# Start position of the even layer's attention heads in the static step schedule

A Trainium2 kernel in raw Bass, reviewed for correctness before it was run.

## The reference

~~~python
import math
import jax, jax.numpy as jnp
from jax import lax
import numpy as np
D_MODEL = 1024
BATCH = 1
SEQ = 256
DEPTH = 2
A_WIDTH = D_MODEL // 2
A_GROUPS = 4
A_GROUP_CH = A_WIDTH // A_GROUPS
A_CHUNK = 128
B_HEAD_DIM = 64
B_HEADS = (D_MODEL // 2) // B_HEAD_DIM
B_WIDTH = B_HEADS * B_HEAD_DIM
MOBA_BLOCK = 256
MOBA_TOPK = 3
MOBA_Q_CHUNK = 8
C_HEAD_DIM = 64
C_HEADS = D_MODEL // C_HEAD_DIM
C_WIDTH = C_HEADS * C_HEAD_DIM
DILATED_CONFIGS = ((128, 1), (512, 4), (2048, 16))
DIL_BLOCK = 128
EVEN_IN = 3 * A_WIDTH + 4 * B_WIDTH
EVEN_MIX = A_WIDTH + B_WIDTH
ODD_IN = 4 * C_WIDTH
N_EVEN = (DEPTH + 1) // 2
N_ODD = DEPTH // 2
NORM_EPS = 1e-6
kernel_name = "hybrid_gmlp_moba_dilated_trunk"
def rms_norm(x, g):
    xf = x.astype(jnp.float32)
    y = xf * lax.rsqrt(jnp.mean(xf * xf, axis=-1, keepdims=True) + NORM_EPS)
    return (y * g.astype(jnp.float32)).astype(x.dtype)
def layer_norm(x, g, b):
    xf = x.astype(jnp.float32)
    mu = jnp.mean(xf, axis=-1, keepdims=True)
    xc = xf - mu
    y = xc * lax.rsqrt(jnp.mean(xc * xc, axis=-1, keepdims=True) + NORM_EPS)
    return (y * g.astype(jnp.float32) + b.astype(jnp.float32)).astype(x.dtype)
def chunked_gmlp(u, v, ln_g, ln_b, w_s, b_s):
    Bn, S, _ = u.shape
    u = jax.nn.gelu(u)
    v = layer_norm(jax.nn.gelu(v), ln_g, ln_b)
    vc = v.reshape(Bn, S // A_CHUNK, A_CHUNK, A_GROUPS, A_GROUP_CH)
    w = jnp.tril(w_s).astype(v.dtype)
    mixed = jnp.einsum('gts,bnsgc->bntgc', w, vc) + b_s.T.astype(v.dtype)[None, None, :, :, None]
    return u * mixed.reshape(Bn, S, A_WIDTH)
def moba_attention(q, k, v):
    Bn, S, H, dh = q.shape
    Sp = -(-S // MOBA_BLOCK) * MOBA_BLOCK
    pad = ((0, 0), (0, Sp - S), (0, 0), (0, 0))
    q, k, v = [jnp.pad(t, pad).transpose(0, 2, 1, 3) for t in (q, k, v)]
    nb = Sp // MOBA_BLOCK
    topk = min(MOBA_TOPK, nb)
    scale = dh ** -0.5
    kb = k.reshape(Bn, H, nb, MOBA_BLOCK, dh)
    vb = v.reshape(Bn, H, nb, MOBA_BLOCK, dh)
    k_mean = jnp.mean(kb.astype(jnp.float32), axis=3)
    gate = jnp.einsum('bhsd,bhnd->bhsn', q.astype(jnp.float32), k_mean)
    pos = jnp.arange(Sp)
    past = jnp.arange(nb)[None, :] < (pos // MOBA_BLOCK)[:, None]
    gate = jnp.where(past[None, None], gate, -jnp.inf)
    top_val, top_idx = lax.top_k(gate, topk)
    sel_valid = jnp.isfinite(top_val)
    flat_idx = (jnp.arange(Bn)[:, None, None, None] * H
                + jnp.arange(H)[None, :, None, None]) * nb + top_idx
    kb_flat = kb.reshape(Bn * H * nb, MOBA_BLOCK, dh)
    vb_flat = vb.reshape(Bn * H * nb, MOBA_BLOCK, dh)
    Tq = MOBA_Q_CHUNK
    n_q = Sp // Tq
    q_ch = q.reshape(Bn, H, n_q, Tq, dh).transpose(2, 0, 1, 3, 4)
    idx_ch = flat_idx.reshape(Bn, H, n_q, Tq, topk).transpose(2, 0, 1, 3, 4)
    val_ch = sel_valid.reshape(Bn, H, n_q, Tq, topk).transpose(2, 0, 1, 3, 4)
    n_sel = topk * MOBA_BLOCK
    def step(args):
        qc, ic, vc_, c = args
        blk = (c * Tq) // MOBA_BLOCK
        k_sel = jnp.take(kb_flat, ic, axis=0)
        v_sel = jnp.take(vb_flat, ic, axis=0)
        k_own = lax.dynamic_slice_in_dim(k, blk * MOBA_BLOCK, MOBA_BLOCK, axis=2)
        v_own = lax.dynamic_slice_in_dim(v, blk * MOBA_BLOCK, MOBA_BLOCK, axis=2)
        l_sel = jnp.einsum('bhqd,bhqnkd->bhqnk', qc, k_sel).astype(jnp.float32) * scale
        l_sel = jnp.where(vc_[..., None], l_sel, -jnp.inf).reshape(Bn, H, Tq, n_sel)
        l_own = jnp.einsum('bhqd,bhkd->bhqk', qc, k_own).astype(jnp.float32) * scale
        qpos = c * Tq + jnp.arange(Tq)
        kpos = blk * MOBA_BLOCK + jnp.arange(MOBA_BLOCK)
        l_own = jnp.where((kpos[None, :] <= qpos[:, None])[None, None], l_own, -jnp.inf)
        p = jax.nn.softmax(jnp.concatenate([l_sel, l_own], axis=-1), axis=-1)
        p_sel = p[..., :n_sel].reshape(Bn, H, Tq, topk, MOBA_BLOCK).astype(v.dtype)
        p_own = p[..., n_sel:].astype(v.dtype)
        return (jnp.einsum('bhqnk,bhqnkd->bhqd', p_sel, v_sel)
                + jnp.einsum('bhqk,bhkd->bhqd', p_own, v_own))
    out = lax.map(step, (q_ch, idx_ch, val_ch, jnp.arange(n_q)))
    out = out.transpose(1, 0, 3, 2, 4).reshape(Bn, Sp, H, dh)
    return out[:, :S]
def dilated_window_attention(q, k, v, window, dil):
    Bn, S, H, dh = q.shape
    n_back = window // dil
    L = DIL_BLOCK
    span = dil * L
    Sp = -(-S // span) * span
    M = Sp // dil
    nb = M // L
    def to_blocks(t):
        t = jnp.pad(t, ((0, 0), (0, Sp - S), (0, 0), (0, 0)))
        return t.reshape(Bn, M, dil, H, dh).transpose(0, 2, 1, 3, 4).reshape(Bn, dil, nb, L, H, dh)
    def with_prev(t):
        prev = jnp.pad(t, ((0, 0), (0, 0), (1, 0), (0, 0), (0, 0), (0, 0)))[:, :, :-1]
        return jnp.concatenate([prev, t], axis=3)
    qb, kb, vb = to_blocks(q), to_blocks(k), to_blocks(v)
    kc, vc = with_prev(kb), with_prev(vb)
    logits = jnp.einsum('brnihd,brnjhd->brnhij', qb, kc).astype(jnp.float32) * (dh ** -0.5)
    i = jnp.arange(L)[:, None]
    j = jnp.arange(2 * L)[None, :]
    rel = L + i - j
    band = (rel >= 0) & (rel <= n_back)
    valid = band[None] & ((jnp.arange(nb)[:, None, None] > 0) | (j >= L)[None])
    logits = jnp.where(valid[None, None, :, None], logits, -jnp.inf)
    m = jnp.max(logits, axis=-1, keepdims=True)
    p = jnp.exp(logits - m)
    den = jnp.sum(p, axis=-1)
    o = jnp.einsum('brnhij,brnjhd->brnihd', p.astype(v.dtype), vc).astype(jnp.float32)
    o = o / den.transpose(0, 1, 2, 4, 3)[..., None]
    lse = (m[..., 0] + jnp.log(den)).transpose(0, 1, 2, 4, 3)
    o = o.reshape(Bn, dil, M, H, dh).transpose(0, 2, 1, 3, 4).reshape(Bn, Sp, H, dh)[:, :S]
    lse = lse.reshape(Bn, dil, M, H).transpose(0, 2, 1, 3).reshape(Bn, Sp, H)[:, :S]
    return o, lse
def dilated_mixture(q, k, v):
    outs, lses = [], []
    for window, dil in DILATED_CONFIGS:
        o, l = dilated_window_attention(q, k, v, window, dil)
        outs.append(o)
        lses.append(l)
    wts = jax.nn.softmax(jnp.stack(lses, axis=0), axis=0)
    y = jnp.einsum('gbsh,gbshd->bshd', wts, jnp.stack(outs, axis=0))
    return y.astype(q.dtype)
def even_layer(hn, w_in, w_out, ln_g, ln_b, w_s, b_s):
    Bn, S, _ = hn.shape
    z = hn @ w_in
    cuts = [A_WIDTH, 2 * A_WIDTH, 3 * A_WIDTH, 3 * A_WIDTH + B_WIDTH,
            3 * A_WIDTH + 2 * B_WIDTH, 3 * A_WIDTH + 3 * B_WIDTH]
    u, v, g_a, q, k, vv, g_b = jnp.split(z, cuts, axis=-1)
    y_a = chunked_gmlp(u, v, ln_g, ln_b, w_s, b_s) * jax.nn.silu(g_a)
    hs = (Bn, S, B_HEADS, B_HEAD_DIM)
    y_b = moba_attention(q.reshape(hs), k.reshape(hs), vv.reshape(hs)).reshape(Bn, S, B_WIDTH)
    y_b = y_b * jax.nn.silu(g_b)
    return jnp.concatenate([y_a, y_b], axis=-1) @ w_out
def odd_layer(hn, w_in, w_out):
    Bn, S, _ = hn.shape
    z = hn @ w_in
    q, k, v, g = jnp.split(z, [C_WIDTH, 2 * C_WIDTH, 3 * C_WIDTH], axis=-1)
    hs = (Bn, S, C_HEADS, C_HEAD_DIM)
    y = dilated_mixture(q.reshape(hs), k.reshape(hs), v.reshape(hs)).reshape(Bn, S, C_WIDTH)
    return (y * jax.nn.silu(g)) @ w_out
def setup_inputs(seed: int = 0) -> dict:
    key = jax.random.key(seed)
    ks = jax.random.split(key, 11)
    f32 = jnp.float32
    nrm = jax.random.normal
    return {
        "x": nrm(ks[0], (BATCH, SEQ, D_MODEL), f32),
        "norm_g": 1.0 + 0.05 * nrm(ks[1], (DEPTH, D_MODEL), f32),
        "final_norm_g": 1.0 + 0.05 * nrm(ks[2], (D_MODEL,), f32),
        "ab_w_in": nrm(ks[3], (N_EVEN, D_MODEL, EVEN_IN), f32) * D_MODEL ** -0.5,
        "ab_w_out": nrm(ks[4], (N_EVEN, EVEN_MIX, D_MODEL), f32) * EVEN_MIX ** -0.5,
        "gmlp_ln_g": 1.0 + 0.05 * nrm(ks[5], (N_EVEN, A_WIDTH), f32),
        "gmlp_ln_b": 0.02 * nrm(ks[6], (N_EVEN, A_WIDTH), f32),
        "gmlp_w_s": nrm(ks[7], (N_EVEN, A_GROUPS, A_CHUNK, A_CHUNK), f32) * A_CHUNK ** -0.5,
        "gmlp_b_s": 1.0 + 0.1 * nrm(ks[8], (N_EVEN, A_GROUPS, A_CHUNK), f32),
        "c_w_in": nrm(ks[9], (N_ODD, D_MODEL, ODD_IN), f32) * D_MODEL ** -0.5,
        "c_w_out": nrm(ks[10], (N_ODD, C_WIDTH, D_MODEL), f32) * C_WIDTH ** -0.5,
    }
def reference(x, norm_g, final_norm_g, ab_w_in, ab_w_out, gmlp_ln_g, gmlp_ln_b,
              gmlp_w_s, gmlp_b_s, c_w_in, c_w_out):
    h = x
    for layer in range(DEPTH):
        idx = layer // 2
        hn = rms_norm(h, norm_g[layer])
        if layer % 2 == 0:
            h = h + even_layer(hn, ab_w_in[idx], ab_w_out[idx], gmlp_ln_g[idx],
                               gmlp_ln_b[idx], gmlp_w_s[idx], gmlp_b_s[idx])
        else:
            h = h + odd_layer(hn, c_w_in[idx], c_w_out[idx])
    return rms_norm(h, final_norm_g)
_drawn_inputs = setup_inputs
def setup_inputs(seed=0):
    import zlib
    import numpy as np
    out = dict(_drawn_inputs(seed))
    spreads = {}
    factors = {'gmlp_ln_g': 6.24, 'gmlp_ln_b': 23.588, 'gmlp_b_s': 3.219}
    for name, (base, spread) in spreads.items():
        noise = np.random.default_rng([zlib.crc32(name.encode()), seed]).standard_normal(out[name].shape)
        drawn = base * np.exp(spread * noise) if base else spread * noise
        out[name] = __import__('jax').numpy.asarray(drawn.astype(out[name].dtype))
    for name, factor in factors.items():
        out[name] = (out[name] * factor).astype(out[name].dtype)
    return out
~~~

## The kernel before

This version passed the check below.

Parts that the change does not touch are left out, as marked.

~~~python
import math
from contextlib import ExitStack
import concourse.bass as bass
from concourse import mybir
from concourse.alu_op_type import AluOpType as ALU
P = 128
SEQ = 256
TILES = SEQ // P
D = 1024
CHUNKS = D // P
BLOCK = 512
HALF_CHUNKS = CHUNKS // 2
HEAD = 64
EVEN_HEADS = 8
ODD_HEADS = 16
GROUPS = 4
EPS = 1e-6
SCALE = HEAD ** -0.5
MASKED = -1e30
GELU_C = math.sqrt(2.0 / math.pi)
GELU_A = 0.044715
RAW_SLOTS = 3
SPLIT_SLOTS = 9
SOON, AHEAD, RATE, MOST_TURNS, LAG = 3, 12, 1.3, 2.0, 1
def plan():
    halves, groups, items = [], [], []
    def whole(matrix, column, kind, place):
        g = len(groups)
        groups.append((kind, place))
        for part in range(2):
            h = len(halves)
            halves.append((matrix, part * HALF_CHUNKS, column))
            items.extend((g, h, q, None) for q in range(2))
    def output(matrix, parts):
        g = len(groups)
        groups.extend([("residual", 0), ("residual", 1)])
        for part in parts:
            h = len(halves)
            halves.extend((matrix, part * HALF_CHUNKS, c * BLOCK) for c in range(2))
            for tile in range(TILES):
                items.extend((g + tile, h + c, q, c) for c in range(2) for q in range(2))
    u, v, ga, q, k, vv, gb = (i * BLOCK for i in range(7))
    groups.extend([("value_half", 0), ("value_half", 1)])
    halves.extend(("even_in", part * HALF_CHUNKS, vv) for part in range(2))
    for tile in range(TILES):
        items.extend((tile, i, q_, 0) for i in range(2) for q_ in range(2))
    whole("even_in", q, "query", 0)
    whole("even_in", k, "key", 0)
    whole("even_in", v, "gelu", 1)
    whole("even_in", gb, "gate", 1)
    whole("even_in", u, "gelu", 0)
    whole("even_in", ga, "gate", 0)
    output("even_out", (1, 0))
    g, h = len(groups), len(halves)
    groups.extend([("value_tile", 0), ("value_tile", 1)])
    halves.extend(("odd_in", part * HALF_CHUNKS, 2 * D + c * BLOCK) for c in range(2) for part in range(2))
    for tile in range(TILES):
        items.extend((g + tile, h + i, q, i // 2) for i in range(4) for q in range(2))
    for c in range(2):
        whole("odd_in", c * BLOCK, "query", c)
        whole("odd_in", D + c * BLOCK, "key", c)
    for c in range(2):
        whole("odd_in", 3 * D + c * BLOCK, "gate", c)
    output("odd_out", (0, 1))
    return halves, groups, items
HALVES, GROUPS_OF_BANKS, ITEMS = plan()
LAST_ITEM_OF_GROUP = {item[0]: n for n, item in enumerate(ITEMS)}
LAST_ITEM_OF_QUARTER = {2 * item[1] + item[2]: n for n, item in enumerate(ITEMS)}
VALUE_KINDS = ("value_half", "value_tile")
SPLIT_KINDS = ("query", "key")
def steps():
    out, split = [("hidden", 0), ("round", 0), ("rest", 0), ("first_scale", 1)], 1
    first_item = {}
    for n, item in enumerate(ITEMS):
        first_item.setdefault(item[0], n)
    extra = {}
    def at(position, *what):
        extra.setdefault(position, []).extend(what)
    def heads(first_position, numbers, pace):
        for n, head in enumerate(numbers):
            p = first_position + pace(n)
            at(p, ("scores", head))
            at(p + 3, ("transpose", head))
            if head % 2:
                at(p + 5, ("values", head // 2))
    at(6, ("hidden", 1))
    even_attention = 2 * first_item[4]
    at(even_attention - 8, ("ws", 0))
    heads(even_attention + 1, range(EVEN_HEADS), lambda n: 2 * n)
    at(2 * first_item[2] + 4, ("windows", 0))
    behind_v = 2 * first_item[5]
    at(behind_v, ("gelu_inner", 4))
    at(behind_v + 1, ("gelu_outer", 4))
    at(behind_v + 3, ("layer_norm", 0))
    at(behind_v + 5, ("layer_norm", 1))
    behind_gb = 2 * first_item[6]
    at(behind_gb + 1, ("mix", 0))
    at(behind_gb + 2, ("mix", 1))
    at(behind_gb + 4, ("gating", 0))
    for i in range(4):
        at(behind_gb + 5 + i, ("y_chunk", i))
    behind_u = 2 * first_item[7]
    at(behind_u, ("gelu_inner", 6))
    at(behind_u + 1, ("gelu_outer", 6))
    at(behind_u + 3, ("mix_u", 0))
    at(behind_u + 5, ("mix_u", 1))
    out_even = 2 * first_item[8]
    at(out_even + 4, ("gating", 1))
    for i in range(4):
        at(out_even + 7 + 2 * i, ("y_chunk", 4 + i))
    v_odd = 2 * first_item[10]
    at(v_odd - 12, ("residual", 0, 0))
    at(v_odd - 8, ("residual", 0, 1), ("scale", 0))
    at(v_odd - 3, ("hidden", 2))
    at(v_odd - 2, ("residual", 1, 0))
    at(v_odd, ("residual", 1, 1), ("scale", 1))
    at(v_odd + 12, ("hidden", 3))
    odd_attention = 2 * first_item[14] + 1
    heads(odd_attention, range(EVEN_HEADS, EVEN_HEADS + 8), lambda n: 2 * n)
    heads(2 * first_item[16] + 1, range(EVEN_HEADS + 8, EVEN_HEADS + 16), lambda n: n + n // 2)
    g0 = 2 * first_item[17]
    at(g0 + 1, ("gating", 2))
    for i in range(4):
        at(g0 + 2 + 2 * i, ("y_chunk", 8 + i))
    out_odd = 2 * first_item[18]
    at(out_odd + 3, ("gating", 3))
    for i in range(4):
        at(out_odd + 7 + 2 * i, ("y_chunk", 12 + i))
    end = 2 * len(ITEMS)
    at(end - 12, ("residual", 2, 0))
    at(end - 8, ("residual", 2, 1), ("scale", 2))
    at(end - 4, ("residual", 3, 0))
    first_use = {}
    for n, item in enumerate(ITEMS):
        first_use.setdefault(2 * item[1] + item[2], n)
    freed, turns, rounded = {}, 0.0, []
    for n, item in enumerate(ITEMS):
        turns = min(turns + (RATE if item[3] is None else RATE / 2), MOST_TURNS)
        for half in range(2):
            while half == 0 and split < 2 * len(HALVES):
                soon = first_use[split] <= n + SOON
                before = split - SPLIT_SLOTS
                if before >= 0 and freed.get(before, n) > n - (1 if soon else 2):
                    break
                if not soon and (turns < 1.0 or first_use[split] > n + AHEAD):
                    break
                out.append(("round", split))
                rounded.append(split)
                split += 1
                turns = max(turns - 1.0, -1.0)
            while rounded and (len(rounded) > LAG or first_use[rounded[0]] <= n + 1):
                out.append(("rest", rounded.pop(0)))
            out.extend(extra.pop(2 * n + half, ()))
            out.append(("product", n, half))
        if LAST_ITEM_OF_QUARTER[2 * item[1] + item[2]] == n:
            freed[2 * item[1] + item[2]] = n
        g = item[0]
        if LAST_ITEM_OF_GROUP[g] == n and GROUPS_OF_BANKS[g][0] not in ("gelu", "residual"):
            out.append(("evacuate", g))
    assert not extra, extra
    out.extend([("residual", 3, 1), ("scale", 3)])
    return out
def count_of_kind(kinds, group):
    return sum(k in kinds for k, _ in GROUPS_OF_BANKS[: group + 1])
def build(nc, x, norm_g, final_norm_g, ab_w_in, ab_w_out, gmlp_ln_g, gmlp_ln_b, gmlp_w_s, gmlp_b_s,
          c_w_in, c_w_out, out):
    fp32 = mybir.dt.float32
    fp32r = mybir.dt.float32r
    int32 = mybir.dt.int32
    ACT = mybir.ActivationFunctionType
    matrices = {"even_in": ab_w_in[0], "even_out": ab_w_out[0], "odd_in": c_w_in[0], "odd_out": c_w_out[0]}
    order = steps()
    x_tiles = x[0].rearrange("(t p) c -> t p c", p=P)
    out_tiles = out[0].rearrange("(t p) c -> t p c", p=P)
    N_HEADS = EVEN_HEADS + ODD_HEADS
    ctx = ExitStack()
    with ctx:
        def sb(name, shape, dtype=fp32):
            return ctx.enter_context(nc.sbuf_tensor(name, shape, dtype))
        def sem(name):
            return ctx.enter_context(nc.semaphore(name))
        ctx.enter_context(nc.allow_non_contiguous_dma(reason="a bias of 512 numbers, once"))
        w_raw = sb("w_raw", [P, RAW_SLOTS, HALF_CHUNKS, BLOCK])
        w_hi = sb("w_hi", [P, SPLIT_SLOTS, HALF_CHUNKS // 2, BLOCK], fp32r)
        w_lo = sb("w_lo", [P, SPLIT_SLOTS, HALF_CHUNKS // 2, BLOCK], fp32r)
        h = sb("h", [P, TILES, D])
        hn = sb("hn", [P, TILES, D])
        hnT_hi = sb("hnT_hi", [P, CHUNKS, SEQ], fp32r)
        hnT_lo = sb("hnT_lo", [P, CHUNKS, SEQ], fp32r)
        yT_hi = sb("yT_hi", [P, CHUNKS, SEQ], fp32r)
        yT_lo = sb("yT_lo", [P, CHUNKS, SEQ], fp32r)
        q_own = sb("q_own", [P, 2 * HALF_CHUNKS, SEQ], fp32r)
        k_own = sb("k_own", [P, 2 * HALF_CHUNKS, SEQ], fp32r)
        k_low = sb("k_low", [P, 2, HALF_CHUNKS, SEQ], fp32r)
        v = sb("v", [P, TILES, D])
        gate = sb("gate", [P, 2, TILES, BLOCK])
        y = sb("y", [P, TILES, D])
        tanh = sb("tanh", [P, TILES, BLOCK])
        probs = sb("probs", [P, 2, 3 * P])
        probsT = sb("probsT", [P, 2, 3 * P])
        least = sb("least", [P, N_HEADS, 2])
        den = sb("den", [P, N_HEADS, 2])
        rden = sb("rden", [P, N_HEADS, 2])
        mask_even = sb("mask_even", [P, 2 * P])
        mask_odd = sb("mask_odd", [P, 2 * P])
        ident = sb("ident", [P, P])
        bias_s = sb("bias_s", [P, GROUPS])
        sumsq = sb("sumsq", [P, 6, 2])
        rstd = sb("rstd", [P, 8])
        power = sb("power", [P, 1])
        moments = sb("moments", [P, TILES, nc.vector.BN_STATS_DIM])
        meanvar = sb("meanvar", [P, TILES, nc.vector.BN_AGGR_DIM])
        gain = gate[:, 0, :, :].rearrange("p a b -> p (a b)")
        ws = tanh[:, 0, :].rearrange("p (b s) -> p b s", s=P)
        wsT = hn[:, 0, 0:BLOCK].rearrange("p (b t) -> p b t", t=P)
        q_stack = (yT_hi, yT_hi, q_own)
        k_twice = (yT_lo, yT_lo, k_own)
        k_rest = (k_low[:, 0], k_low[:, 0], k_low[:, 1])
        ln_g, ln_b = v[:, 0, BLOCK:D], v[:, 1, BLOCK:D]
        rel = probs[:, :, 0:P].bitcast(int32)
        rel4 = gate[:, 0, 0, 0:2 * P].bitcast(int32)
        rel16 = gate[:, 0, 0, 2 * P:4 * P].bitcast(int32)
        rel_i = gate[:, 1, 0, 0:2 * P].bitcast(int32)
        n_held = gate[:, 1, 1, 0:2 * P]
        part_a = gate[:, 0, 1, 0:2 * P]
        part_b = gate[:, 0, 1, 2 * P:4 * P]
        in_window = gate[:, 1, 1, 2 * P:4 * P]
        banks = [ctx.enter_context(nc.psum_tensor(f"products{i}", [P, BLOCK], fp32)) for i in range(4)]
        score_banks = [ctx.enter_context(nc.psum_tensor(f"scores{i}", [P, BLOCK], fp32)) for i in range(2)]
        turn_bank = ctx.enter_context(nc.psum_tensor("turned", [P, BLOCK], fp32))
        value_bank = ctx.enter_context(nc.psum_tensor("attended", [P, BLOCK], fp32))
        free_half = value_bank[:, 2 * P:4 * P]
        w_loaded = [sem(f"w_loaded{i}") for i in range(RAW_SLOTS)]
        x_loaded = [sem(f"x_loaded{i}") for i in range(TILES)]
        gain_loaded = [sem(f"gain_loaded{i}") for i in range(3)]
        ws_loaded, ln_loaded, bias_loaded = sem("ws_loaded"), sem("ln_loaded"), sem("bias_loaded")
        stored = sem("stored")
        hi_ready, lo_ready = sem("hi_ready"), sem("lo_ready")
        products_done = sem("products_done")
        act_emptied, dve_emptied = sem("act_emptied"), sem("dve_emptied")
        heads_high, keys_twice, heads_low = sem("heads_high"), sem("keys_twice"), sem("heads_low")
        const_pool, const_dve = sem("const_pool"), sem("const_dve")
        iota_ready, mask_count = sem("iota_ready"), sem("mask_count")
        mask_built = sem("mask_built")
        ws_masked, ws_turned, wsT_ready = sem("ws_masked"), sem("ws_turned"), sem("wsT_ready")
        squares_dve = sem("squares_dve")
        squares, sum_sq, mean_sq, rstd_ready = sem("squares"), sem("sum_sq"), sem("mean_sq"), sem("rstd_ready")
        with_gain, final_act = sem("with_gain"), sem("final_act")
        first_gain, first_scaled = sem("first_gain"), sem("first_scaled")
        w_first, table = sem("w_first"), sem("table")
        added, scaled = sem("added"), sem("scaled")
        hidden_turned, hidden_hi, hidden_ready = sem("hidden_turned"), sem("hidden_hi"), sem("hidden_ready")
        scores_done, masked, probs_ready = sem("scores_done"), sem("masked"), sem("probs_ready")
        probs_turned, probsT_ready = sem("probs_turned"), sem("probsT_ready")
        values_done, inverted, attended = sem("values_done"), sem("inverted"), sem("attended")
        squared, inner_ready = sem("squared"), sem("inner_ready")
        tanh_ready = sem("tanh_ready")
        stats, stats2, centred, v_normed = sem("stats"), sem("stats2"), sem("centred"), sem("v_normed")
        ln_plus = sem("ln_plus")
        mix_done, mixed = sem("mix_done"), sem("mixed")
        gated = sem("gated")
        y_turned, y_hi, y_lo = sem("y_turned"), sem("y_hi"), sem("y_lo")
        def pair(group):
            return banks[2 * (group % 2)], banks[2 * (group % 2) + 1]
        def wait_emptied(engine, group):
            if GROUPS_OF_BANKS[group][0] in VALUE_KINDS:
                engine.wait_ge(act_emptied, count_of_kind(VALUE_KINDS, group))
            elif GROUPS_OF_BANKS[group][0] in SPLIT_KINDS:
                engine.wait_ge(heads_low, 2 * count_of_kind(SPLIT_KINDS, group))
            elif GROUPS_OF_BANKS[group][0] == "residual":
                engine.wait_ge(added, 2 * count_of_kind(("residual",), group))
            else:
                engine.wait_ge(dve_emptied, count_of_kind(("gate", "gelu"), group))
        def dve_emptied_before(group):
            return count_of_kind(("gate", "gelu"), group - 1)
        def tanh_writes_before(group):
            return TILES * dve_emptied_before(group)
        def value_column(head):
            return HEAD * (head if head < EVEN_HEADS else head - EVEN_HEADS)
        def rows_of(side):
            return slice(side * HEAD, (side + 1) * HEAD)
        def set_of_heads(group):
            return count_of_kind(SPLIT_KINDS, group - 1) // 2
        def heads_of(bank, side):
            return slice(4 * bank + side, 4 * bank + side + 3, 2)
        def y_place(n):
            chunk = (4, 5, 6, 7, 0, 1, 2, 3)[n] if n < CHUNKS else n - CHUNKS
            alone = n in range(8, 12)
            return chunk, (free_half if n % 2 == 0 or alone else turn_bank[:, 0:2 * P]), alone
# ... lines 290 to 477 left out
        def _(dve):
# ... lines 479 to 530 left out
            for step in order:
# ... lines 532 to 600 left out
                elif what == "gating":
                    for t in range(TILES):
# ... lines 603 to 608 left out
                        else:
                            c = {0: 1, 2: 0, 3: 1}[n]
                            dve.wait_ge(attended, {0: EVEN_HEADS, 2: EVEN_HEADS + 8, 3: N_HEADS}[n] // 2)
                            dve.wait_ge(dve_emptied, dve_emptied_before({0: 5, 2: 16, 3: 17}[n]) + 1)
                            cols = slice((c if n else 1) * BLOCK, (c + 1 if n else 2) * BLOCK)
                            last = nc.vector.tensor_tensor(y[:, t, cols], y[:, t, cols], gate[:, c, t, :], ALU.mult)
                    last.then_inc(gated, 1)
                elif what == "scores":
                    mask = mask_even if n < EVEN_HEADS else mask_odd
                    dve.wait_ge(scores_done, n + 1)
                    if n == 0:
                        dve.wait_ge(const_pool, 2)
                    if n == EVEN_HEADS:
                        dve.wait_ge(mask_built, 2)
                    if n >= 2:
# ... lines 624 to 629 left out
                elif what == "values":
                    pair_of = slice(2 * n, 2 * n + 2)
                    dve.wait_ge(values_done, n + 1)
                    chain(nc.vector.reciprocal(rden[:, pair_of, :], den[:, pair_of, :]), inverted, n + 1)
                    column = value_column(2 * n) + (BLOCK if n < EVEN_HEADS // 2 else 0)
                    nc.vector.tensor_tensor(
                        y[:, :, column:column + 2 * HEAD].rearrange("p t (a d) -> p a t d", a=2),
# ... lines 637 to 659 left out
        def _(pe):
# ... lines 661 to 675 left out
            for step in order:
# ... lines 677 to 727 left out
                elif what == "scores":
                    heads_set, i = n // 8, n % 8
                    if n in (0, EVEN_HEADS):
                        pe.wait_ge(act_emptied, TILES if n == 0 else 2 * TILES)
                    if i % 4 == 0:
# ... lines 733 to 769 left out
                elif what == "mix":
                    pe.wait_ge(wsT_ready, 1)
                    pe.wait_ge(v_normed, n + 1)
                    pe.wait_ge(masked, EVEN_HEADS)
                    for g in range(GROUPS):
                        cols = slice(BLOCK + g * P, BLOCK + (g + 1) * P)
# ... lines 776 to 778 left out
                elif what == "y_chunk":
# ... lines 780 to 788 left out
                    if n % 4 == 1:
                        pe.wait_ge(probsT_ready, {1: EVEN_HEADS, 5: EVEN_HEADS, 9: EVEN_HEADS, 13: N_HEADS}[n])
                    for t in range(TILES):
                        last = turn(place[:, t * P:(t + 1) * P], y[:, t, chunk * P:(chunk + 1) * P])
# ... lines 793 to 802 left out
_NAMES = ("x", "norm_g", "final_norm_g", "ab_w_in", "ab_w_out", "gmlp_ln_g", "gmlp_ln_b", "gmlp_w_s", "gmlp_b_s",
          "c_w_in", "c_w_out")
def kernel(**inputs):
# ... lines 806 to 810 left out
    for name in _NAMES:
        a = np.ascontiguousarray(inputs[name])
        arrays[f"in_{name}"] = a
        args.append(nc.dram_tensor(f"in_{name}", a.shape, mybir.dt.from_np(a.dtype), kind="ExternalInput").ap())
    out = nc.dram_tensor("out_0", (1, SEQ, D), mybir.dt.float32, kind="ExternalOutput").ap()
# ... lines 816 to 819 left out
~~~

## The change

The schedule from `steps()` interleaves attention work with the projection products at numbered half-item positions. This version starts the eight even-layer heads two positions later, at `even_attention + 3`. The query and key groups then have one more product item in which to be evacuated and split before the first scores need them. The pace of two positions per head and the offsets among scores, transpose and values stay as they were.

~~~diff
--- before.py
+++ after.py
@@ -85,9 +85,9 @@
                 at(p + 5, ("values", head // 2))
     at(6, ("hidden", 1))
     even_attention = 2 * first_item[4]
     at(even_attention - 8, ("ws", 0))
-    heads(even_attention + 1, range(EVEN_HEADS), lambda n: 2 * n)
+    heads(even_attention + 3, range(EVEN_HEADS), lambda n: 2 * n)
     at(2 * first_item[2] + 4, ("windows", 0))
     behind_v = 2 * first_item[5]
     at(behind_v, ("gelu_inner", 4))
     at(behind_v + 1, ("gelu_outer", 4))
~~~

## The check

The check is the build for the chip, then a run in the instruction-level simulator with its race detector on. The run must end, and the outputs must be finite and agree with the reference within bounds. The ways it can end:

A. it passes
B. a data race: two accesses to the same memory (SBUF, PSUM or DRAM) that nothing orders, a PSUM bank conflict among them
C. a semaphore race: a wait that different increments can meet, or an increment or clear that is not ordered with a wait and can change what the wait sees
D. deadlock or hang: instructions wait on each other for ever, whether the build finds the cycle, the simulator stops, or the run times out
E. NaN or inf turns up in an output or on the way
F. wrong values: finite, but they differ from the reference by more than the check allows
G. a read of memory that was never written or still holds another tile's data, or an access out of bounds
H. the build refuses the kernel: no space, an operand or instruction that the hardware rules do not allow, or a check of the builder such as low-precision accumulation
I. the chip stops the program with an error

## The review, before the run

The change moves only entries of `order`. ACT, DVE and PE each walk that list, so the question is whether any wait now stands before the step that satisfies it on the same engine.

**Positions.** The first two groups take 8 items and each `whole` takes 4. Groups 2 to 7 therefore start at items 8, 12, 16, 20, 24 and 28, and `even_attention = 2 * first_item[4]` is 32.
- Before, head n had scores at 33+2n, transpose at 36+2n, and values (odd n) at 38+2n.
- After, these are 35+2n, 38+2n and 40+2n.
- Head 7 moves from 47/50/52 to 49/52/54.
- The last even pair, `("values", 3)`, moves from 52 to 54.

The fixed steps behind group 6 do not move. `behind_gb` is 48, so mix 0 is at 49, mix 1 at 50, `("gating", 0)` at 52, and y_chunk 0 to 3 at 53 to 56.

**Mix against scores: safe.** `pe.wait_ge(masked, EVEN_HEADS)` needs head 7 masked. Scores 7 and mix 0 now share position 49. `heads(...)` runs before `at(behind_gb + 1, ...)`, so scores 7 is still listed first. This has become a tie, but it is ordered correctly on PE and DVE.

**Gating against values: the least trusted place.** For n = 0 the DVE executes `dve.wait_ge(attended, {0: EVEN_HEADS, ...}[n] // 2)`, which is `attended >= 4`.
- The thresholds 4, 8 and 12 match one increment per head pair. The increment itself is in the left-out lines.
- The producer is the DVE's own `values` step, the `nc.vector.tensor_tensor` into `y`.
- Before, values 3 and gating 0 tied at 52. Values was inserted first, so the count reached 4 just in time, with no slack.
- Now values 0, 1 and 2 stand at 42, 46 and 50, gating 0 at 52, and values 3 at 54.
- When the DVE reaches gating 0, `attended` is 3. The fourth increment is later in the DVE's own stream.

The Trainium skill's "PSUM — Partial Sum Buffer" page says VectorE's queue is strict FIFO, so nothing later can pass the wait. The DVE waits for itself for ever, and the other engines then stall behind it. PE should be caught too: y_chunk 0 at 53 consumes gated data and now stands before values 3 on PE at 54.

The wait is a needed one. Values 3 writes columns 896 to 1023 of `y`, and gating 0 multiplies columns 512 to 1023.

**Other waits of gating 0: safe.** `dve_emptied_before(5) + 1` is 2. Group 4 is emptied by its gelu steps at 40 and 41. Group 5 is evacuated after item 23, before position 48.

**Odd layer, for comparison: safe.** Values 7 is at 164 against gating 2 at 169. Values 11 is at 176 against gating 3 at 179.

**Head-to-head reuse: safe.** The spacing among heads is unchanged, so the two slots of `probs`, `probsT` and the score banks see the same relative order of scores, transposes and values.

**Earlier producers: safe.** Query and key evacuations now lead the first scores by more. The `ws` and `windows` steps at 24 and 20 stay ahead of the heads.

**Schedule build: safe.** All moved positions lie below 2·104, so `assert not extra` holds.

**Races, NaN and numerics.** No shape, dtype or address changes. Up to position 52 the same semaphores guard the same buffers, so nothing visible should fail before the stall.

Chances: A 2%, B 1%, C 1%, D 94%, E 0%, F 1%, G 1%, H 0%, I 0%.

Forecast: D

## The result

The version deadlocked.

~~~text
DeadlockException: Deadlock detected!
simulate(): machine quiescent with 6 timeline(s) still parked — deadlock:
  core 0 I-1862: parked on SemWait { wait: SyncWait { sync_type: semaphore, id: 162, ant_name: Some("gated"), wait_mode: sem_ge_imm, wait_value: Some(1), wait_reg: None }, receive_overhead_ns: 12 }
  core 0 I-188: parked on SemWait { wait: SyncWait { sync_type: semaphore, id: 162, ant_name: Some("gated"), wait_mode: sem_ge_imm, wait_value: Some(2), wait_reg: None }, receive_overhead_ns: 8 }
  core 0 I-400: parked on SemWait { wait: SyncWait { sync_type: semaphore, id: 163, ant_name: Some("y_turned"), wait_mode: sem_ge_imm, wait_value: Some(1), wait_reg: None }, receive_overhead_ns: 8 }
  core 0 I-402: parked on DeviceAcquire { device: Engine { engine: Activation, component: WAIT_STAGE }, role: OTHER, parts: DeviceParts { mask: 65535, mode: 0 } }
  core 0 I-93: parked on SemWait { wait: SyncWait { sync_type: semaphore, id: 113, ant_name: Some("lo_ready"), wait_mode: sem_ge_imm, wait_value: Some(30), wait_reg: None }, receive_overhead_ns: 0 }
  core 0 I-945: parked on SemWait { wait: SyncWait { sync_type: semaphore, id: 151, ant_name: Some("attended"), wait_mode: sem_ge_imm, wait_value: Some(4), wait_reg: None }, receive_overhead_ns: 11 }
  Core 0: DVE waits for an instruction of its own.
  Core 0: DVE is stuck at I-945 (EventSemaphore, just before kernel.py:614): attended (Sem151) is 3 and must be >= 4. DVE I-957 (TensorTensor, kernel.py:635) would add 1, but comes 7 instructions after this wait, on the same engine; 8 more instructions would add to it.
  Core 0: SP is stuck at I-93 (DMACopy, kernel.py:305): lo_ready (Sem113) is 29 and must be >= 30. DVE I-953 (TensorTensor, kernel.py:537) would add 1, but comes 5 instructions after I-945, where DVE is stuck; 46 more instructions would add to it.
  Core 0: PL is stuck at I-188 (DMACopy, kernel.py:362): gated (Sem162) is 0 and must be >= 2. DVE I-949 (TensorTensor, kernel.py:614) would add 1, but comes 3 instructions after I-945, where DVE is stuck; 3 more instructions would add to it.
  Core 0: PE is stuck at I-1862 (EventSemaphore, just before kernel.py:662): gated (Sem162) is 0 and must be >= 1. DVE I-949 (TensorTensor, kernel.py:614) would add 1, but comes 3 instructions after I-945, where DVE is stuck; 3 more instructions would add to it.
  Core 0: ACT is stuck at I-400 (TensorCopy, kernel.py:462): y_turned (Sem163) is 0 and must be >= 1. PE I-1864 (Matmult, kernel.py:662) would add 1, but comes 2 instructions after I-1862, where PE is stuck; 15 more instructions would add to it.
~~~

## The repair

A later version passed the same check. Against the failing version:

~~~diff
--- before.py
+++ after.py
@@ -15,19 +15,19 @@
 ODD_HEADS = 16
 GROUPS = 4
 EPS = 1e-6
 SCALE = HEAD ** -0.5
 MASKED = -1e30
 GELU_C = math.sqrt(2.0 / math.pi)
 GELU_A = 0.044715
 RAW_SLOTS = 3
 SPLIT_SLOTS = 9
-SOON, AHEAD, RATE, MOST_TURNS, LAG = 3, 12, 1.3, 2.0, 1
+SOON, AHEAD, RATE, MOST_TURNS, LAG = 3, 12, 1.6, 2.0, 1
 def plan():
     halves, groups, items = [], [], []
     def whole(matrix, column, kind, place):
         g = len(groups)
         groups.append((kind, place))
         for part in range(2):
             h = len(halves)
             halves.append((matrix, part * HALF_CHUNKS, column))
             items.extend((g, h, q, None) for q in range(2))
@@ -80,19 +80,19 @@
         for n, head in enumerate(numbers):
             p = first_position + pace(n)
             at(p, ("scores", head))
             at(p + 3, ("transpose", head))
             if head % 2:
                 at(p + 5, ("values", head // 2))
     at(6, ("hidden", 1))
     even_attention = 2 * first_item[4]
     at(even_attention - 8, ("ws", 0))
-    heads(even_attention + 3, range(EVEN_HEADS), lambda n: 2 * n)
+    heads(even_attention + 1, range(EVEN_HEADS), lambda n: 2 * n)
     at(2 * first_item[2] + 4, ("windows", 0))
     behind_v = 2 * first_item[5]
     at(behind_v, ("gelu_inner", 4))
     at(behind_v + 1, ("gelu_outer", 4))
     at(behind_v + 3, ("layer_norm", 0))
     at(behind_v + 5, ("layer_norm", 1))
     behind_gb = 2 * first_item[6]
     at(behind_gb + 1, ("mix", 0))
     at(behind_gb + 2, ("mix", 1))
~~~

## Which parts matter

Each of these was run through the same check:

- only the part of the repair at lines 24 to 24 (from `SOON, AHEAD, RATE, MOST_TURNS, LAG = 3, 12, 1.3, 2.0, 1`) of the failing version: deadlocked, as before
- only the part of the repair at lines 89 to 89 (from `heads(even_attention + 3, range(EVEN_HEADS), lambda n: 2 * n)`) of the failing version: passed the check

## Why

The fault is the line `heads(even_attention + 3, range(EVEN_HEADS), lambda n: 2 * n)`. It moves the even heads two positions later and leaves in place the fixed steps that need all of those heads.

**Positions.** The value groups fill items 0 to 7, and groups 2 to 7 start at items 8, 12, 16, 20, 24 and 28. So `even_attention` is 2·16 = 32 and `behind_gb` is 2·24 = 48.
- A pair's values step stands at `p + 5` of its odd head. With `+ 3`, values 0 to 3 stand at 42, 46, 50 and 54.
- `at(behind_gb + 4, ("gating", 0))` stays at 52, and y_chunk 0 stays at 53.
- With `+ 1`, values 3 stood at 52 as well. It came first there, because `heads(...)` runs before that `at(...)` and `extra` keeps insertion order. The earlier version passed with nothing to spare.

**Code order on the DVE.** Values 2 comes first, then gating 0, then values 3. Gating 0 waits on `dve.wait_ge(attended, {0: EVEN_HEADS, ...}[n] // 2)`, which is 8 // 2 = 4. Three pairs have passed, so the count is 3. The fourth increment is on the values 3 `nc.vector.tensor_tensor`, later in the same stream.

The tool reports exactly this: "attended (Sem151) is 3 and must be >= 4. DVE I-957 (TensorTensor, kernel.py:635) would add 1, but comes 7 instructions after this wait, on the same engine". Its "8 more instructions would add to it" gives 3 + 1 + 8 = 12 increments, one for each pair of the 24 heads.

**Code order on PE.** y_chunk 0 at 53 stands before values 3 at 54. PE is held at `gated` ≥ 1, which gating 0 would raise. By the schedule, the products that DVE's values 3 waits for, `dve.wait_ge(values_done, n + 1)`, stand behind that PE wait. So the late start closes a second cycle through PE. Moving gating 0 alone behind values 3 would leave that cycle closed (not run).

**The other stalls follow.**
- ACT waits for `y_turned` from PE.
- SP waits for `lo_ready` ≥ 30. The next increment is five instructions behind the stuck DVE wait.
- The Pool queue, PL in the report, waits for `gated` ≥ 2.

**The repair.** Going back to `even_attention + 1` is the part that counts: that line alone passed the check. It puts values 3 back at 52, ahead of gating 0 at 52 and y_chunk 0 at 53, so both cycles open. It is a cure and does not just silence the check, since the order of production and use is restored and no wait is weakened. It also restores the zero slack. A start of `+ 2` would put values 3 at 53, behind gating 0, and should hang the same way (not run).

The change of `RATE` from 1.3 to 1.6 has nothing to do with the fault: alone it deadlocked as before. `RATE` only governs when `round` steps, and the `rest` steps behind them, are emitted, and it does not move the numbered `extra` steps.

**Not settled.** Nothing shown tells whether 1.6 brings any gain. Nor does it tell whether `+ 3` would work if gating 0 and its four y_chunk steps moved two positions later too (not run).

## On a chip

The hang would happen on a chip as well, because the DVE's own instruction order puts the wait ahead of the only remaining increments of `attended`. This rests on the code and on the Trainium skill's "Debugging Trainium Hangs", which lists unsatisfiable semaphore waits as a cause of kernel hangs and says that such a run ends in an execution timeout. No chip run is shown.

## The review in hindsight

The forecast was right, and the deciding step was: "When the DVE reaches gating 0, `attended` is 3. The fourth increment is later in the DVE's own stream." The tool's count, threshold and engine all match. What got there was turning each step into a numbered position, before and after, and seeing that the old tie at 52 held only by insertion order.

The second reading, that PE would be caught at y_chunk 0 before values 3, was also borne out: PE is parked on `gated` ≥ 1. The inference there that y_chunk waits on `gated` concerned lines left out, and the tool confirmed it.

The closing of the mix suspicion held too. PE got past mix 0 and mix 1 to y_chunk 0, so the new tie of scores 7 and mix 0 at 49 was in the right order.

There is no real flaw to name in the forecast.

## What to carry to other kernels

When one static list orders several engines' streams, moving one family of steps calls for recomputing the position of its last member against every fixed step that waits for the whole family. A wait whose producer is on the same engine must come later in that engine's list than the increments it counts; the skill's "PSUM — Partial Sum Buffer" page calls the VectorE queue strict FIFO. Two steps at the same position, the second waiting for the first and ordered only by insertion, have no slack: a shift that crosses the tie can turn a passing schedule into a hang. Check the other engines' lists for the same inversion, as PE here had its own.
